# A change to a kernel

A Trainium2 kernel in Tile. Each change is traced through the code before it is run; then its result is given, and at the end why.

## The inputs

From the reference program:

~~~python
D_MODEL = 1024
BATCH = 1
SEQ = 512
DEPTH = 1
LRU_WIDTH = 1024
LRU_BLOCKS = 16
LRU_BLOCK_W = LRU_WIDTH // LRU_BLOCKS
CONV_WIDTH = 4
LRU_C = 8.0
HEAD_DIM = 64
N_Q_HEADS = 16
N_KV_HEADS = 4
Q_PER_KV = N_Q_HEADS // N_KV_HEADS
ATTN_WIDTH = N_Q_HEADS * HEAD_DIM
KV_WIDTH = N_KV_HEADS * HEAD_DIM
WINDOW = 128
BLOCK = 128
ROPE_THETA = 10000.0
D_FF = 2816
MACARON_SCALE = 0.5
NORM_EPS = 1e-6
MASK_VALUE = -1e30
IN_WIDTH = 2 * LRU_WIDTH + ATTN_WIDTH + 2 * KV_WIDTH + 2 * D_MODEL
IN_SPLITS = (
    LRU_WIDTH,
    2 * LRU_WIDTH,
    2 * LRU_WIDTH + ATTN_WIDTH,
    2 * LRU_WIDTH + ATTN_WIDTH + KV_WIDTH,
    2 * LRU_WIDTH + ATTN_WIDTH + 2 * KV_WIDTH,
    2 * LRU_WIDTH + ATTN_WIDTH + 2 * KV_WIDTH + D_MODEL,
)
kernel_name = "hybrid_rglru_swa_sink_macaron_block"
_drawn_inputs = setup_inputs
def setup_inputs(seed: int = 0) -> dict:
    key = jax.random.key(seed)
    ks = jax.random.split(key, 24)
    def nrm(k, shape, scale):
        return jax.random.normal(k, shape, jnp.float32) * scale
    def gain(k, shape):
        return 1.0 + 0.05 * jax.random.normal(k, shape, jnp.float32)
    u = jax.random.uniform(ks[13], (DEPTH, LRU_WIDTH), jnp.float32, minval=0.9, maxval=0.999)
    a0 = u ** (1.0 / LRU_C)
    lam = jnp.log(a0) - jnp.log1p(-a0)
    return {
        "x": nrm(ks[0], (BATCH, SEQ, D_MODEL), 1.0),
        "ffn1_pre_g": gain(ks[1], (DEPTH, D_MODEL)),
        "ffn1_w_gu": nrm(ks[2], (DEPTH, D_MODEL, 2 * D_FF), D_MODEL ** -0.5),
        "ffn1_w_down": nrm(ks[3], (DEPTH, D_FF, D_MODEL), D_FF ** -0.5),
        "ffn1_post_g": gain(ks[4], (DEPTH, D_MODEL)),
        "mix_pre_g": gain(ks[5], (DEPTH, D_MODEL)),
        "w_in": nrm(ks[6], (DEPTH, D_MODEL, IN_WIDTH), D_MODEL ** -0.5),
        "conv_w": nrm(ks[7], (DEPTH, CONV_WIDTH, LRU_WIDTH), CONV_WIDTH ** -0.5),
        "conv_b": nrm(ks[8], (DEPTH, LRU_WIDTH), 0.01),
        "lru_w_a": nrm(ks[9], (DEPTH, LRU_BLOCKS, LRU_BLOCK_W, LRU_BLOCK_W), LRU_BLOCK_W ** -0.5),
        "lru_b_a": nrm(ks[10], (DEPTH, LRU_WIDTH), 0.01),
        "lru_w_x": nrm(ks[11], (DEPTH, LRU_BLOCKS, LRU_BLOCK_W, LRU_BLOCK_W), LRU_BLOCK_W ** -0.5),
        "lru_b_x": nrm(ks[12], (DEPTH, LRU_WIDTH), 0.01),
        "lru_lambda": lam,
        "attn_sinks": nrm(ks[14], (DEPTH, N_Q_HEADS), 0.5),
        "w_proj_lru": nrm(ks[15], (DEPTH, LRU_WIDTH, D_MODEL), LRU_WIDTH ** -0.5),
        "w_proj_attn": nrm(ks[16], (DEPTH, ATTN_WIDTH, D_MODEL), ATTN_WIDTH ** -0.5),
        "w_out": nrm(ks[17], (DEPTH, D_MODEL, D_MODEL), D_MODEL ** -0.5),
        "mix_post_g": gain(ks[18], (DEPTH, D_MODEL)),
        "ffn2_pre_g": gain(ks[19], (DEPTH, D_MODEL)),
        "ffn2_w_gu": nrm(ks[20], (DEPTH, D_MODEL, 2 * D_FF), D_MODEL ** -0.5),
        "ffn2_w_down": nrm(ks[21], (DEPTH, D_FF, D_MODEL), D_FF ** -0.5),
        "ffn2_post_g": gain(ks[22], (DEPTH, D_MODEL)),
    }
def setup_inputs(seed=0):
    import zlib
    import numpy as np
    out = dict(_drawn_inputs(seed))
    spreads = {}
    factors = {'lru_b_a': 32.715, 'lru_b_x': 22.541, 'attn_sinks': 4.726, 'ffn2_post_g': 3.575}
    for name, (base, spread) in spreads.items():
        noise = np.random.default_rng([zlib.crc32(name.encode()), seed]).standard_normal(out[name].shape)
        drawn = base * np.exp(spread * noise) if base else spread * noise
        out[name] = __import__('jax').numpy.asarray(drawn.astype(out[name].dtype))
    for name, factor in factors.items():
        out[name] = (out[name] * factor).astype(out[name].dtype)
    return out
~~~

## The kernel

This version passes the check below. Parts that the changes do not touch are left out, as marked.

~~~python
from contextlib import ExitStack
import concourse.bass as bass
import concourse.tile as tile
from concourse import mybir
from concourse.masks import make_identity
from concourse._compat import with_exitstack
F32 = mybir.dt.float32
F32R = mybir.dt.float32r
AF = mybir.ActivationFunctionType
ALU = mybir.AluOpType
AX = mybir.AxisListType
PSUM = bass.MemoryType.PSUM
DRAM = bass.MemoryType.DRAM
P = 128
LRU_LAG = (2, 2)
ATT_LAG = (3, 2)
WARM = 10
JSTD = {"f1": 6, "f2": 4}
FEATURE_LAG = {"b1": (7, 9, 7, 3), "b2": (1, 1, 5, 6)}
ATT_GATES = (2, 3, 4, 5, 6, 7)
T = 512
NT = T // P
D = 1024
KD = D // P
FF = 2816
KF = FF // P
KS = KF // 2
GROUPS = ((0, 4), (4, 4), (8, 4), (12, 4), (16, 3), (19, 3))
KHALVES = ((0, 1, 4), (2, 3, 5))
EPS = 1e-6
NH = 16
NKV = 4
HD = 64
SQRT_2_PI = 0.7978845608028654
GELU_C = 0.044715
@with_exitstack
def hybrid_block_kernel(ctx, tc, x, xt, g1, w_first, gains, gu1, gs1, dn1, w_x, w_gate, w_q, w_k, w_v, w_gl, w_ga, w_pl, w_pa,
                        w_o, gu2, gs2, dn2, vecs, bd, sinks, rope, mask, out):
    nc = tc.nc
    V, A, G, PE, SP = nc.vector, nc.scalar, nc.gpsimd, nc.tensor, nc.sync
    const = ctx.enter_context(tc.tile_pool(name="const", bufs=1))
    big = ctx.enter_context(tc.tile_pool(name="big", bufs=19))
    t4p = ctx.enter_context(tc.tile_pool(name="t4p", bufs=8))
    t2p = ctx.enter_context(tc.tile_pool(name="t2p", bufs=10))
    small = ctx.enter_context(tc.tile_pool(name="small", bufs=8))
    psum = ctx.enter_context(tc.tile_pool(name="psum", bufs=8, space=PSUM))
    dram = ctx.enter_context(tc.tile_pool(name="dram", bufs=1, space=DRAM))
    def bank(name):
        return psum.tile([P, 512], F32, name=name, tag="bank")
    def t4(name, dtype=F32):
        return t4p.tile([P, 1024], dtype, name=name, tag="t4")
    def t2(name, dtype=F32):
        return t2p.tile([P, 512], dtype, name=name, tag="t2")
    def b8(name, shape, dtype=F32):
        return big.tile(shape, dtype, name=name, tag="b8")
    def sm(name, n=1):
        return small.tile([P, n], F32, name=name, tag=f"sm{n}")
# ... lines 58 to 60 left out
    osums = dram.tile([P, 4, 4 * 512], F32, name="osums")
    osum = [osums[:, i, :] for i in range(4)]
    for gu, dn in ((gu1, dn1), (gu2, dn2)):
        worder += [gu[j, i] for j in range(gu.shape[0]) for i in range(2)]
        caps.append(len(worder))
        sums = [dram.tile([P, KS * 512], F32, name=f"wsum{len(wsum)}{i}") for i in range(4)]
        s1, s2, s3, s4 = sums
        wsum[len(wsum)] = (dn, sums)
        for w in (dn[0], dn[1], s4, s2, s1, s3, dn[3]):
            worder += [w[:, i:min(i + 1024, KS * 512)] for i in range(0, KS * 512, 1024)]
        if gu is gu1:
            worder += [w_x[c] for c in range(4)] + [w_k[i] for i in range(2)] + [w_v[i] for i in range(2)]
            worder += [w_x[c] for c in range(4, 8)] + [w_q[i] for i in range(4)]
            worder += [w_gate[c] for c in range(8)] + [w_q[i] for i in range(4, 8)]
            worder += [w[c] for c in range(8) for w in (w_gl, w_pl)]
            worder += [w[c] for c in range(8) for w in (w_ga, w_pa)]
            t1, t2_, t3, t4_ = osum
            for w in (w_o[0], w_o[1], t2_, t1, w_o[3], t3, t4_):
                worder += [w[:, i:i + 1024] for i in (0, 1024)]
    AHEAD = 2
    RAHEAD = [3]
    raws = []
    wready = []
    wdma = []
    wpos = [0]
    caps.append(len(worder))
    wcap = [caps[0]]
    def wload(upto):
        while len(raws) < min(upto, wcap[0]):
            n = len(raws)
            raw = t4(f"wraw{n}")[:, :worder[n].shape[-1]]
            wdma.append(SP.dma_start(raw, worder[n]))
            raws.append(raw)
    whi = []
    def wround(upto):
        while len(whi) < min(upto, wcap[0]):
            n = len(whi)
            wload(n + 1)
            w = b8(f"w{n}", [P, 2, 1024], F32R)[:, :, :worder[n].shape[-1]]
            A.copy(w[:, 0, :], raws[n])
            whi.append(w)
    def wsplit(upto, eng=V):
        while len(wready) < min(upto, wcap[0]):
            n = len(wready)
            wround(n + 1)
            w = whi[n]
            eng.tensor_tensor(out=w[:, 1, :], in0=raws[n], in1=w[:, 0, :].bitcast(F32),
                            op=ALU.subtract)
            wready.append((w[:, 0, :], w[:, 1, :]))
            wload(n + 1 + RAHEAD[0])
    def wget():
        i = wpos[0]
        wpos[0] += 1
        wsplit(i + 1 + AHEAD)
        return wready[i]
    def wnow():
        i = wpos[0]
        wpos[0] += 1
        wsplit(i + 1)
        return wready[i]
    live = []
    def run(gens):
        gens = list(gens)
        while gens:
            for gen in list(gens):
                n = next(gen, -1)
                if n is None:
                    continue
                gens.remove(gen)
                if n > 0:
                    live.append([gen, n])
    def start(gen):
        run([gen])
    def tick():
        for item in list(live):
            item[1] -= 1
            if item[1] <= 0:
                n = next(item[0], None)
                if n is None:
                    live.remove(item)
                else:
                    item[1] = n
    def mm3(o, ah, al, bh, bl, start, stop, reopen=False):
        PE.matmul(o, lhsT=ah, rhs=bh, start=start, stop=False, skip_group_check=reopen)
        PE.matmul(o, lhsT=ah, rhs=bl, start=False, stop=False, skip_group_check=reopen)
        PE.matmul(o, lhsT=al, rhs=bh, start=False, stop=stop, skip_group_check=reopen)
    def gain_pair(i, n, name):
        t = b8(name, [P, 2, D])
        for j in range(n):
            (SP if name == "g_pre1" else A).dma_start(t[:, j, :], gains[i + j].partition_broadcast(P))
        return t[:, 0, :], t[:, 1, :]
    xv = x.rearrange("(t p) d -> t p d", p=P)
    ov = out.rearrange("(t p) d -> t p d", p=P)
    warm = t2("warm", F32R)
    V.memset(warm.bitcast(F32), 0.0)
    wtab = sm("wtab")
    A.activation(wtab, warm.bitcast(F32)[:, :1], AF.Tanh)
    wb = bank("warm")
    for i in range(WARM):
        PE.matmul(wb, lhsT=warm[:, :P], rhs=warm, start=i == 0, stop=i == WARM - 1)
    g1v = const.tile([P, KD], F32, name="g1v")
# ... lines 162 to 165 left out
    for k in range(KD):
        xk, wk = xs[k // 4][:, k % 4, :], wf[k // 4][:, k % 4, :]
        SP.dma_start(xk, xt[k])
        SP.dma_start(wk, w_first[k])
        first_in.append((xk, wk))
    xin = []
    for t in range(NT):
        wload(min(t + 1, RAHEAD[0]))
        xin.append(t4(f"x_{t}"))
        SP.dma_start(xin[t], xv[t])
    ident = const.tile([P, P], F32, name="ident")
    make_identity(nc, ident)
    ones = t2("ones", F32R)[:, :P]
    G.memset(ones.bitcast(F32), 1.0)
    mhalf = const.tile([P, 1], F32, name="mhalf")
    G.memset(mhalf, -0.5)
    def rstd(ms, name):
        r = sm(name)
        G.tensor_tensor(out=r, in0=ms, in1=mhalf, op=ALU.pow)
        return r
    def new_u(name):
        return [[b8(f"{name}{p}{i}", [P, 4, T], F32R) for i in range(2)] for p in "hl"]
    def at(u, part, k, tok):
        return u[part][k // 4][:, k % 4, tok]
    def to_features(un, t, u, name, raw=None):
        keep = []
        for half in range(2):
            b = bank(f"{name}tp{t}{half}")
            for i in range(4):
                k = 4 * half + i
                PE.transpose(out=b[:, i * P:(i + 1) * P], in_=un[:, k * P:(k + 1) * P], identity=ident)
            bv = b.rearrange("p (k t) -> p k t", k=4)
            ts_ = slice(t * P, (t + 1) * P)
            uh, ul = u[0][half][:, :, ts_], u[1][half][:, :, ts_]
            A.copy(uh, bv)
            V.tensor_tensor(out=ul, in0=bv, in1=uh.bitcast(F32), op=ALU.subtract)
            if raw is not None:
                keep.append((raw[half][:, :, ts_], bv))
        for z, bv in keep:
            A.copy(z, bv)
    def feat_chunk(b, w, u, tok):
        wh, wl = w
        for k in range(KD):
            ks = slice(k * P, (k + 1) * P)
            mm3(b[:, tok], wh[:, ks], wl[:, ks], at(u, 0, k, tok), at(u, 1, k, tok), k == 0, k == KD - 1)
    ALL = slice(0, T)
    HALVES = (slice(0, T // 2), slice(T // 2, T))
    def first_four(u, name, done):
        first = []
        for i in range(4):
            first.append((wget(), bank(f"{name}{i}")))
        for tok in HALVES:
            for i, (w, b) in enumerate(first):
                feat_chunk(b, w, u, tok)
                tick()
                if tok is HALVES[1]:
                    done(i, b)
    def first_six(u, name, done, early):
        first = []
        for i in range(6):
            first.append((wnow(), bank(f"{name}{i}")))
            if i < 5:
                wsplit(wpos[0] + 1)
            feat_chunk(first[i][1], first[i][0], u, HALVES[0])
            tick()
        for i, (w, b) in enumerate(first):
            if i == 2:
                early()
            if i >= 4:
                wsplit(wpos[0] + i - 3)
            feat_chunk(b, w, u, HALVES[1])
            tick()
            done(i, b)
    def split_chunk(p, ph, pl, i):
        A.copy(ph[:, i, :], p[:, i, :])
        V.tensor_tensor(out=pl[:, i, :], in0=p[:, i, :], in1=ph[:, i, :].bitcast(F32), op=ALU.subtract)
    def gate_up(u, name, first, fast, then, rs=None, j0=2):
        ps = []
        def slot(j):
            g = j // 4 if j < 16 else 4 + (j >= 19)
            if g == len(ps):
                ps.append(b8(f"{name}p{g}", [P, GROUPS[g][1], T]))
            return ps[g][:, j - GROUPS[g][0], :]
        def tail(j, bg, bu):
            dst = slot(j)
            s = t2(f"{name}s{j}")
            if rs is not None:
                gs, us = t2(f"{name}gs{j}"), t2(f"{name}us{j}")
                V.tensor_tensor(out=gs, in0=bg, in1=rs(), op=ALU.mult)
                V.tensor_tensor(out=us, in0=bu, in1=rs(), op=ALU.mult)
                bg, bu = gs, us
            A.activation(s, bg, AF.Tanh, scale=0.5)
            V.scalar_tensor_tensor(out=s, in0=s, scalar=1.0, in1=bg, op0=ALU.add, op1=ALU.mult)
            V.scalar_tensor_tensor(out=dst, in0=s, scalar=0.5, in1=bu, op0=ALU.mult, op1=ALU.mult)
        bs = []
        def done(i, b):
            bs.append(b)
            if i % 2 == 1:
                tail(i // 2, bs[i - 1], b)
        run = paired(fast, name, slot, then(ps))
        loads = []
        def early():
            if not loads:
                loads.append(next(run))
        first(u, f"{name}f", done, early)
        for j in range(j0, JSTD[name]):
# ... lines 272 to 281 left out
            tail(j, *bb)
        while live:
            tick()
        for _ in run:
            pass
    def paired(fast, name, slot, then):
# ... lines 288 to 291 left out
        def load(k):
            if k < n:
                st[k]["L"], st[k]["R"] = (t4(f"{name}{z}{k}").rearrange("p (a b) -> p a b", a=2) for z in "LR")
                for i, z in ((1, "L"), (0, "R")):
                    SP.dma_start(st[k][z].rearrange("p a b -> p (a b)"), src[k, i])
        def sums(k):
            d = st[k]
            L, R = d["L"], d["R"]
            d["M"] = M = t4(f"{name}M{k}").rearrange("p (a b) -> p a b", a=2)
            d["N"] = N = t2(f"{name}N{k}")
            for o, a, b in ((M[:, 1], R[:, 1], L[:, 0]), (L[:, 0], L[:, 0], L[:, 1]), (M[:, 0], R[:, 1], L[:, 0]),
                            (N, R[:, 0], M[:, 0])):
                V.tensor_tensor(out=o, in0=a, in1=b, op=ALU.add)
        def parts(k, w):
            d = st[k]
            raw = d["RMLN"[w - 1]]
            if w == 4:
                d["W4"] = t4(f"{name}W4{k}", F32R).rearrange("p (s b) -> p s b", s=2)
            else:
                d[f"W{w}"] = b8(f"{name}W{w}{k}", [P, 2, 2, 512], F32R)
            t = d[f"W{w}"]
            A.copy(t[:, 0], raw)
            V.tensor_tensor(out=t[:, 1], in0=raw, in1=t[:, 0].bitcast(F32), op=ALU.subtract)
        def product(i, k, start):
            d = st[k]
            o = d[" XYXQXXQ"[i]][:, lo_]
            w, slot = {1: (1, 1), 2: (1, 0), 3: (4, None), 4: (3, 1), 5: (3, 0), 6: (2, 0), 7: (2, 1)}[i]
            t = d[f"W{w}"]
            wh, wl = (t[:, 0], t[:, 1]) if slot is None else (t[:, 0, slot], t[:, 1, slot])
            bh, bl = mv[i]
            for k4 in range(4):
                ks = slice(k4 * P, (k4 + 1) * P)
                mm3(o, wh[:, ks], wl[:, ks], bh[:, k4, :], bl[:, k4, :], start and k4 == 0, k4 == 3, True)
        def snap(k, key):
            d = st[k]
            if key == "s1":
                d["sn"] = t2(f"{name}sn{k}")
                d["s1"], d["s2"] = d["sn"][:, lo_], d["sn"][:, hi_]
            if key == "sW":
                d["sW"] = t2(f"{name}sw{k}")[:, lo_]
            A.copy(d[key], d["X"][:, lo_])
        def add(k, key):
            d = st[k]
            if key == 11:
                d["a"], d["b"] = t2(f"{name}ca{k}"), t2(f"{name}cb{k}")
                V.tensor_tensor(out=d["a"][:, lo_], in0=d["Y"][:, lo_], in1=d["s1"], op=ALU.add)
            elif key == 22:
                V.tensor_tensor(out=d["b"][:, hi_], in0=d["Q"][:, lo_], in1=d["sW"], op=ALU.add)
            else:
                V.tensor_tensor(out=d["b"][:, lo_], in0=d["Q"][:, lo_], in1=d["s2"], op=ALU.add)
# ... lines 342 to 361 left out
        sums(0)
        parts(0, 1)
        parts(0, 2)
        yield
        dn, (s1, s2, s3, s4) = wsum[0 if name == "f1" else 1]
        plan = ((s1, dn[2], dn[3]), (s3, dn[0], dn[2]), (s2, dn[0], s1), (s4, dn[1], s2))
        cuts = [slice(i, min(i + 2048, KS * 512)) for i in range(0, KS * 512, 2048)]
        plan = [(o[:, c], a[:, c], b[:, c]) for o, a, b in plan for c in cuts]
        def presum(k):
            if k < len(plan):
                SP.dma_start(plan[k][0], plan[k][1])
            if 0 <= k - 2 < len(plan):
                G.dma_start(plan[k - 2][0], plan[k - 2][2], accum_op=ALU.add)
        def period(k):
            c, o, d = k < n, k - 1, k + 1
            if k == n - 1:
                wcap[0] = caps[caps.index(wcap[0]) + 1]
                wload(wpos[0] + RAHEAD[0])
            if k >= 2:
                add(k - 2, 21)
                finish(k - 2)
            if d < n:
                sums(d)
                parts(d, 1)
            if c:
                st[k]["X"], st[k]["Y"], st[k]["Q"] = (bank(f"{name}{z}{k}") for z in "XYQ")
# ... lines 388 to 397 left out
            if k == n - 1:
                wsplit(wpos[0] + AHEAD)
                next(then)
            if k == n:
                next(then)
            if c:
                product(6, k, False)
                product(7, k, True)
                if d < n:
                    parts(d, 2)
                snap(k, "s2")
            if o >= 0:
                product(3, o, False)
                product(4, o, False)
            if c:
                parts(k, 3)
                parts(k, 4)
            if k == n - 1:
                next(then)
                wsplit(wpos[0] + AHEAD + 1)
            load(k + 3)
            presum(k)
        with tc.manual_schedule():
            for k in range(n + 1):
                period(k)
            add(n - 1, 21)
            finish(n - 1)
    def boundary(src, dst, g_post, g_pre, u, scale, name, raw=None, then=None, unit=1.0):
        rhs = []
        def residual():
            t = len(rhs)
            if t < NT:
                rh = b8(f"{name}rh{t}", [P, 2, D])
                A.dma_start(rh[:, 0, :], src[t])
                rhs.append(rh)
        cols = (slice(0, 512), slice(512, 1024))
        sq, parts, late = {}, {}, {}
        def half(t, i, z, sign=1.0, o=None, wait=False):
            if t not in sq:
                sq[t], parts[t], late[t] = sm(f"{name}ps{t}", 2), [None, None], []
                wait = wait or i == 1
            else:
                wait = True
            if o is None:
                while len(rhs) <= t:
                    residual()
                o = rhs[t][:, 1, cols[i]]
            A.activation(t4(f"{name}sq{t}{i}")[:, :512], z, AF.Square, scale=unit / 32.0, accum_out=sq[t][:, i:i + 1])
            parts[t][i] = o
            def gain():
                V.scalar_tensor_tensor(out=o, in0=z, scalar=sign * scale * unit, in1=g_post[:, cols[i]],
                                       op0=ALU.mult, op1=ALU.mult)
            if wait:
                late[t].append(gain)
            else:
                gain()
        def inverse(ms, z):
            me = sm(f"{name}{z}e")
            V.tensor_scalar(out=me, in0=ms[:, 0:1], scalar1=ms[:, 1:2], scalar2=EPS, op0=ALU.add, op1=ALU.add)
            return rstd(me, f"{name}{z}r")
        def epilogue(t):
            while len(rhs) < min(t + 2, NT):
                residual()
            res, h = rhs[t][:, 0, :], rhs[t][:, 1, :]
            r = inverse(sq[t], f"p{t}")
            for gain in late[t]:
                gain()
            yield
            if g_pre is not None:
                ms, un = sm(f"{name}ms{t}", 2), t4(f"{name}un{t}")
            for i in range(2):
                V.scalar_tensor_tensor(out=h[:, cols[i]], in0=parts[t][i], scalar=r, in1=res[:, cols[i]],
                                       op0=ALU.mult, op1=ALU.add)
                if g_pre is None:
                    (SP if i == 0 else A).dma_start(dst[t][:, cols[i]], h[:, cols[i]])
                else:
                    A.activation(un[:, cols[i]], h[:, cols[i]], AF.Square, scale=1.0 / 32.0, accum_out=ms[:, i:i + 1])
            if g_pre is None:
                return
            A.dma_start(dst[t], h)
            yield
            r = inverse(ms, f"n{t}")
            yield
            for i in range(2):
                V.scalar_tensor_tensor(out=un[:, cols[i]], in0=h[:, cols[i]], scalar=r, in1=g_pre[:, cols[i]],
                                       op0=ALU.mult, op1=ALU.mult)
            yield FEATURE_LAG[name][t]
            to_features(un, t, u, f"{name}n", raw)
            if then is not None and t == NT - 1:
                start(then())
        return half, epilogue, residual
    def down(ps, name):
        lo_, hi_ = slice(0, 256), slice(256, 512)
        groups = range(3)
        def raw(h, tok, g):
            return ps[KHALVES[h][g]][:, :, tok]
        def B11(g):
            return raw(0, hi_, g)
        def B12(g):
            return raw(0, lo_, g)
        def B21(g):
            return raw(1, hi_, g)
        def B22(g):
            return raw(1, lo_, g)
        T2 = [None] * 3
        ops = {}
        def op(i, g, z, sign=1.0):
            m = z.shape[1]
            o = b8(f"{name}y{i}{g}", [P, 2, 4, 256], F32R)[:, :, :m, :]
            ops[i, g] = o
            if sign == 1.0:
                A.copy(o[:, 0], z)
                V.tensor_tensor(out=o[:, 1], in0=z, in1=o[:, 0].bitcast(F32), op=ALU.subtract)
            else:
                A.activation(o[:, 0], z, AF.Copy, scale=sign)
                V.scalar_tensor_tensor(out=o[:, 1], in0=z, scalar=sign, in1=o[:, 0].bitcast(F32), op0=ALU.mult,
                                       op1=ALU.subtract)
        def tsum(o, a, b, f):
            V.tensor_tensor(out=o, in0=a, in1=b, op=f)
        def t2sum(g):
            T2[g] = t4(f"{name}T2{g}").rearrange("p (k t) -> p k t", k=4)[:, :GROUPS[KHALVES[1][g]][1], :]
            tsum(T2[g], B22(g), B11(g), ALU.add)
        def each(*fs):
            return [lambda f=f, g=g: f(g) for g in groups for f in fs]
        o2, o4 = each(lambda g: op(2, g, B21(g))), each(lambda g: op(4, g, B21(g)))
        prep = {
            1: [None, None, o2[0], o2[1], None, o2[2]],
            2: each(lambda g: op(3, g, B22(g)), lambda g: tsum(B11(g), B11(g), B12(g), ALU.subtract)),
            3: each(t2sum, lambda g: op(6, g, T2[g], -1.0)),
            6: each(lambda g: op(5, g, B11(g)), lambda g: tsum(B12(g), B22(g), B12(g), ALU.subtract)),
            5: each(lambda g: op(7, g, B12(g)), lambda g: tsum(B21(g), T2[g], B21(g), ALU.subtract)),
            7: [o4[0], None, o4[1], None, o4[2], None],
        }
# ... lines 531 to 535 left out
        X, Y, Q = ([bank(f"{name}{z}{t}") for t in range(2)] for z in "XYQ")
        dst = {1: X, 2: Y, 3: Q, 4: X, 5: Q, 6: X, 7: X}
        sn = {}
        def unit(i, c, w, tiles):
            g, m = min(c // 4, 2), c % 4
            y = ops[i, g]
            n = c % 2 * 512
            for t in tiles:
                ts_ = slice(t * P, (t + 1) * P)
                first = c == 0 and i in (1, 2, 3)
                mm3(dst[i][t], y[:, 0, m, ts_], y[:, 1, m, ts_], w[0][:, n:n + 512], w[1][:, n:n + 512], first,
                    c == KS - 1, True)
        def snap(key, z):
            sn[key] = [t2(f"{name}{key}{t}") for t in range(2)]
            for t in range(2):
                A.copy(sn[key][t], z[t])
        def plus(key, z):
            for t in range(2):
                V.tensor_tensor(out=sn[key][t], in0=z[t], in1=sn[key][t], op=ALU.add)
        def piece(i, c):
            w = wget()
            f = prep[i][c // 2]
            if f is not None:
                f()
            for cc in range(c, min(c + 2, KS)):
                unit(i, cc, w, range(2))
            tick()
        piece(1, 0)
        half, epilogue, residual = yield
        with tc.manual_schedule():
            for i in (1, 2, 3, 6, 5, 7):
                for c in range(2 * (i == 1), KS if i < 7 else KS - 3, 2):
# ... lines 568 to 613 left out
        yield
    def moving(raw, name, mv):
        lo_, hi_ = slice(0, 256), slice(256, 512)
        t = [t4(f"{name}ts{i}").rearrange("p (k t) -> p k t", k=4) for i in range(2)]
        a, b = raw
        def split(i, z, sign=1.0):
            o = b8(f"{name}m{i}", [P, 2, 4, 256], F32R)
            mv[i] = o[:, 0], o[:, 1]
            A.activation(o[:, 0], z, AF.Copy, scale=sign)
            V.scalar_tensor_tensor(out=o[:, 1], in0=z, scalar=sign, in1=o[:, 0].bitcast(F32), op0=ALU.mult,
                                   op1=ALU.subtract)
        V.tensor_tensor(out=t[0], in0=a[:, :, lo_], in1=a[:, :, hi_], op=ALU.subtract)
        V.tensor_tensor(out=t[1], in0=b[:, :, hi_], in1=t[0], op=ALU.add)
# ... lines 627 to 629 left out
        V.tensor_tensor(out=t3, in0=b[:, :, hi_], in1=a[:, :, hi_], op=ALU.subtract)
# ... lines 631 to 633 left out
        V.tensor_tensor(out=t[1], in0=t[1], in1=b[:, :, lo_], op=ALU.subtract)
        split(4, t[1])
    def blocks(u, mv):
        lo_, hi_ = slice(0, 256), slice(256, 512)
        for i, half, tok in ((1, 0, lo_), (2, 1, lo_), (3, 1, hi_)):
            mv[i] = u[0][half][:, :, tok], u[1][half][:, :, tok]
        return mv
# ... lines 641 to 665 left out
    def scaled():
        lo_, hi_ = slice(0, 256), slice(256, 512)
        def block(i, half, tok):
            o, z = b8(f"u1m{i}", [P, 2, 4, 256], F32R), xs[half][:, :, tok]
            mv1[i] = o[:, 0], o[:, 1]
            A.copy(o[:, 0], z)
            V.tensor_tensor(out=o[:, 1], in0=z, in1=o[:, 0].bitcast(F32), op=ALU.subtract)
# ... lines 673 to 703 left out
    def begin(store, *a):
        def then(ps):
            store.append(down(ps, *a))
            return store[0]
        return then
# ... lines 709 to 712 left out
    hs = [dram.tile([P, D], F32, name=f"h_spill{t}") for t in range(NT)]
    dn_run[0].send(boundary(xv, hs, g_post, g_pre, u2, 0.5, "b1"))
    vec = const.tile([P, 8, KD], F32, name="vec")
    sink = const.tile([P, NH], F32, name="sink")
    cs = t4("cs").rearrange("p (i t) -> p i t", i=2)
    msk = const.tile([P, 2 * P], F32, name="msk")
# ... lines 719 to 723 left out
    hb = const.tile([P, 2, KD], F32, name="hb")
    V.tensor_scalar_mul(hb, vec[:, 5:7, :], 0.5)
    lam = vec[:, 7, :]
    sp = const.tile([P, KD], F32, name="sp")
    z = const.tile([P, KD], F32, name="z")
    q2 = const.tile([P, KD], F32, name="q2")
    A.activation(z, lam, AF.Abs)
    A.activation(z, z, AF.Exp, scale=-1.0)
    V.tensor_scalar_add(q2, z, 2.0)
    V.reciprocal(q2, q2)
    V.tensor_tensor(out=z, in0=z, in1=q2, op=ALU.mult)
    V.tensor_tensor(out=q2, in0=z, in1=z, op=ALU.mult)
    V.tensor_scalar_mul(sp, q2, 1.0 / 17.0)
    for d in range(15, 1, -2):
        V.scalar_tensor_tensor(out=sp, in0=sp, scalar=1.0 / d, in1=q2, op0=ALU.add, op1=ALU.mult)
    V.scalar_tensor_tensor(out=sp, in0=sp, scalar=1.0, in1=z, op0=ALU.add, op1=ALU.mult)
    V.tensor_scalar(out=z, in0=lam, scalar1=-1.0, scalar2=0.0, op0=ALU.mult, op1=ALU.max)
    V.scalar_tensor_tensor(out=sp, in0=sp, scalar=2.0, in1=z, op0=ALU.mult, op1=ALU.add)
    nsp = const.tile([P, KD], F32, name="nsp")
# ... lines 743 to 751 left out
        A.activation(xc, b, AF.Identity, scale=vec[:, 3, c:c + 1], bias=vec[:, 4, c:c + 1])
# ... lines 753 to 757 left out
        V.tensor_tensor(out=xl, in0=xc, in1=xh.bitcast(F32), op=ALU.subtract)
# ... lines 759 to 770 left out
        A.activation(tr, br, AF.Tanh, scale=0.5, bias=hb[:, 0, c:c + 1])
        ti = bx4[:, i, :]
        A.activation(ti, bi, AF.Tanh, scale=0.5, bias=hb[:, 1, c:c + 1])
        V.scalar_tensor_tensor(out=ti, in0=ti, scalar=1.0, in1=xc, op0=ALU.add, op1=ALU.mult)
        A.activation(a4[:, i, :], tr, AF.Exp, scale=nsp[:, c:c + 1], bias=nsp[:, c:c + 1])
        A.activation(tr, tr, AF.Tanh, scale=nsp[:, c:c + 1], bias=nsp[:, c:c + 1])
        A.activation(m4[:, i, :], a4[:, i, :], AF.Square)
        V.scalar_tensor_tensor(out=m4[:, i, :], in0=m4[:, i, :], scalar=1.0, in1=tr, op0=ALU.add, op1=ALU.mult)
# ... lines 779 to 782 left out
        A.activation(m4, m4, AF.Sqrt, scale=-0.25)
# ... lines 784 to 789 left out
    def x_group(gi):
# ... lines 791 to 793 left out
        if gi == 0:
            first_four(u2, "x", lambda c, b: start(lru_chunk(c, b, a4, m4, bx4, c == cr[-1])))
        else:
            for c in cr:
                w = wget()
# ... lines 799 to 802 left out
    def v_group():
        ws = [wget() for _ in range(2)]
        for t in range(NT):
# ... lines 806 to 813 left out
            if t % 2 == 1:
                vv = b.rearrange("p (t g e) -> p t g e", t=2, e=HD)
                for i in range(2):
                    dst = vt[:, t - 1 + i]
                    A.copy(dst[:, :, 0, :], vv[:, i])
                    V.tensor_tensor(out=dst[:, :, 1, :], in0=vv[:, i], in1=dst[:, :, 0, :].bitcast(F32),
                                    op=ALU.subtract)
                tick()
    def rope_pair(name, unit=lambda: None):
        bs = []
        for i in range(2):
# ... lines 825 to 834 left out
        G.tensor_tensor(out=m[0], in0=m[0], in1=m[3], op=ALU.subtract)
        G.tensor_tensor(out=m[2], in0=m[2], in1=m[1], op=ALU.add)
        st = b8(f"{name}st", [P, 4, T], F32R)
        for i, z in enumerate((m[0], m[2])):
            hi, lo = (st[:, 2 * i, :], st[:, 2 * i + 1, :]) if name == "kk" else (st[:, i, :], st[:, 2 + i, :])
            A.copy(hi, z)
            V.tensor_tensor(out=lo, in0=z, in1=hi.bitcast(F32), op=ALU.subtract)
        return st.bitcast(F32)
    def k_pair(kp):
        st = rope_pair("kk")
        yield 1
        dr = dram.tile([P, 4, T], F32, name="k_halves")
        SP.dma_start(dr, st)
        yield 1
        src = dr.rearrange("(i g p) (r s) t -> i r p g (s t)", i=2, g=2, r=2)
        for i in range(2):
            for r in range(4):
                SP.dma_start(kp[i][32 * r:32 * r + 32].rearrange("p g s t -> p g (s t)").bitcast(F32), src[i, r % 2])
    def q_pair(m, unit=lambda: None):
        st = rope_pair(f"q{m}", unit)
        yield 1
        dr = dram.tile([P, 4, T], F32, name=f"q_halves{m}")
        SP.dma_start(dr, st)
        yield 1
        qt = b8(f"qt{m}", [P, 4, T], F32R)
        src = dr.rearrange("(i p) r t -> r p i t", i=4)
        for r in range(4):
            SP.dma_start(qt[32 * r:32 * r + 32].bitcast(F32), src[r])
        qts[m] = qt
    def attend(g, n, kp, vt, y):
        nm = f"at{g}{n}"
        nk = 1 if n == 0 else 2
        W = nk * P
        keys = slice((n - nk + 1) * P, (n + 1) * P)
        s = t4(f"{nm}s")[:, :4 * W].rearrange("p (h w) -> p h w", h=4)
        mk = msk[:, 2 * P - W:].rearrange("p (o w) -> p o w", o=1).broadcast_to([P, 2, W])
        for half in range(2):
            b = bank(f"{nm}b{half}")
            for i in range(2):
                q = qts[g][:, 2 * half + i, n * P:(n + 1) * P]
                o = b[:, i * W:(i + 1) * W]
                for sgn in range(2):
                    PE.matmul(o, lhsT=q, rhs=kp[g // 2][:, g % 2, sgn, keys], start=sgn == 0, stop=sgn == 1)
            V.scalar_tensor_tensor(out=s[:, 2 * half:2 * half + 2, :],
                                   in0=b[:, :2 * W].rearrange("p (h w) -> p h w", h=2), scalar=HD ** -0.5, in1=mk,
                                   op0=ALU.mult, op1=ALU.add)
        sk = sink[:, 4 * g:4 * g + 4]
        mx = sm(f"{nm}m", 4)
        V.reduce_max(mx, s, axis=AX.X)
        V.tensor_tensor(out=mx, in0=mx, in1=sk, op=ALU.max)
        es = sm(f"{nm}e", 4)
        V.tensor_tensor(out=es, in0=sk, in1=mx, op=ALU.subtract)
        V.tensor_scalar_mul(mx, mx, -1.0)
        ss = sm(f"{nm}ss", 4)
        for j in range(4):
            A.activation(s[:, j, :], s[:, j, :], AF.Exp, bias=mx[:, j:j + 1], accum_out=ss[:, j:j + 1])
        A.activation(es, es, AF.Exp)
        V.tensor_tensor(out=ss, in0=ss, in1=es, op=ALU.add)
        V.reciprocal(ss, ss)
        G.tensor_tensor(out=s, in0=s, in1=ss.rearrange("p (h o) -> p h o", o=1).broadcast_to([P, 4, W]), op=ALU.mult)
        yield ATT_LAG[0]
        pt = []
        for kb in range(nk):
            b = bank(f"{nm}t{kb}")
            for j in range(4):
                PE.transpose(out=b[:, j * P:(j + 1) * P], in_=s[:, j, kb * P:(kb + 1) * P], identity=ident)
            ph, pl = t2(f"{nm}ph{kb}", F32R), t2(f"{nm}pl{kb}", F32R)
            A.copy(ph, b)
            V.tensor_tensor(out=pl, in0=b, in1=ph.bitcast(F32), op=ALU.subtract)
            pt.append((ph, pl))
        yield ATT_LAG[1]
        o = bank(f"{nm}o")
        for kb in range(nk):
            v = vt[:, n - nk + 1 + kb, g].rearrange("p s e -> p (s e)")
            for i in range(2):
                PE.matmul(o, lhsT=v, rhs=pt[kb][i], start=kb + i == 0, stop=kb + i == nk)
        r = g % 2
        own, oth = slice(HD * r, HD * r + HD), slice(HD * (1 - r), HD * (1 - r) + HD)
        tmp = t2(f"{nm}c")
        A.copy(tmp[own, :], o[oth, :])
        V.tensor_tensor(out=y[own, :, n * P:(n + 1) * P], in0=o[own, :].rearrange("p (h q) -> p h q", h=4),
                        in1=tmp[own, :].rearrange("p (h q) -> p h q", h=4), op=ALU.add)
    yl = []
    def gate_chunk(c):
        w = wget()
        b = bank(f"gt{c}")
        feat_chunk(b, w, u2, ALL)
        if c % 4 == 0:
            yl.append((b8(f"ylh{c}", [P, 4, T], F32R), b8(f"yll{c}", [P, 4, T], F32R)))
        p = t2(f"gp{c}")
        A.activation(p, b, AF.Square)
        V.scalar_tensor_tensor(out=p, in0=p, scalar=1.0 / GELU_C, in1=b, op0=ALU.add, op1=ALU.mult)
        A.activation(p, p, AF.Tanh, scale=SQRT_2_PI * GELU_C)
        V.scalar_tensor_tensor(out=p, in0=p, scalar=1.0, in1=b, op0=ALU.add, op1=ALU.mult)
        V.scalar_tensor_tensor(out=p, in0=p, scalar=0.5, in1=hl[c // 4][:, c % 4, :], op0=ALU.mult, op1=ALU.mult)
        yh, yo = yl[-1]
        A.copy(yh[:, c % 4, :], p)
        V.tensor_tensor(out=yo[:, c % 4, :], in0=p, in1=yh[:, c % 4, :].bitcast(F32), op=ALU.subtract)
        tick()
    def sig_gate(c, src, name):
        w = wget()
        b = bank(f"{name}g{c}")
        feat_chunk(b, w, u2, ALL)
        s = t2(f"{name}s{c}")
        A.activation(s, b, AF.Tanh, scale=0.5)
        tick()
        wh, wl = wget()
        b = bank(f"{name}p{c}")
        for k in range(KD):
            ks = slice(k * P, (k + 1) * P)
            sh, sl = src[k // 4]
            mm3(b, wh[:, ks], wl[:, ks], sh[:, k % 4, :], sl[:, k % 4, :], k == 0, k == KD - 1)
        tick()
        return s, b
    qts = {}
    x_group(0)
    kp = [b8(f"kp{i}", [P, 2, 2, T], F32R) for i in range(2)]
    vt = b8("vt", [P, NT, NKV, 2, HD], F32R)
    start(k_pair(kp))
    v_group()
    x_group(1)
    for m in range(2):
        start(q_pair(m))
    y0 = b8("ya0", [P, 4, T])
    todo = [(g, n) for n in range(NT) for g in range(2)]
    def next_attend(*a):
        if todo:
            g, n = todo.pop(0)
            start(attend(g, n, kp, vt, y0 if g < 2 else y1))
    oplan = ((0, 2, 0), (2, 3, 2), (1, 3, None), (3, 1, None))
    for c in range(KD):
        gate_chunk(c)
        if c % 2 == 0:
            o, a, _ = oplan[c // 2]
            with tc.issue_after(wdma[wpos[0]].ins):
                SP.dma_start(osum[o], w_o[a])
        if c in ATT_GATES:
            next_attend()
    start(q_pair(2, next_attend))
    start(q_pair(3))
    y1 = b8("ya1", [P, 4, T])
    ya = []
    def split_y(src, name):
        d = b8(f"{name}h", [P, 4, T], F32R), b8(f"{name}l", [P, 4, T], F32R)
        ya.append(d)
        for i in range(4):
            split_chunk(src, *d, i)
            yield 1
    m1 = []
    todo += [(g, n) for n in range(NT) for g in range(2, 4)]
    for c in range(KD):
        s, b = sig_gate(c, yl, "gl")
        if c % 4 == 0:
            m1.append(b8(f"m1{c}", [P, 4, T]))
        V.scalar_tensor_tensor(out=m1[-1][:, c % 4, :], in0=s, scalar=1.0, in1=b, op0=ALU.add, op1=ALU.mult)
        if c == 2:
            start(split_y(y0, "ya0"))
        if c % 2 == 0:
            o, _, b = oplan[c // 2]
            G.dma_start(osum[o], osum[c // 2 - 2] if b is None else w_o[b], accum_op=ALU.add)
        next_attend()
        if c % 2 == 1:
            next_attend()
    while live:
        tick()
    start(split_y(y1, "ya1"))
    while live:
        tick()
    mg = [b8(f"mg{i}", [P, 4, T]) for i in range(2)]
    lo_, hi_ = slice(0, 256), slice(256, 512)
    a11, a21, a12, a22 = (mg[i][:, :, tok] for i in range(2) for tok in (lo_, hi_))
    oop = {}
    def oop_new(i):
        oop[i] = b8(f"oy{i}", [P, 2, 4, 256], F32R)
        return oop[i]
    def oop_split(i, z, sign=1.0, ks=slice(0, 4)):
        o = oop[i] if i in oop else oop_new(i)
        if sign == 1.0:
            A.copy(o[:, 0, ks], z[:, ks])
            V.tensor_tensor(out=o[:, 1, ks], in0=z[:, ks], in1=o[:, 0, ks].bitcast(F32), op=ALU.subtract)
        else:
            A.activation(o[:, 0, ks], z[:, ks], AF.Copy, scale=sign)
            V.scalar_tensor_tensor(out=o[:, 1, ks], in0=z[:, ks], scalar=sign, in1=o[:, 0, ks].bitcast(F32),
                                   op0=ALU.mult, op1=ALU.subtract)
    def osum_tile(name, a, b, f, o=None):
        if o is None:
            o = t4(name).rearrange("p (k t) -> p k t", k=4)
        V.tensor_tensor(out=o, in0=a, in1=b, op=f)
        return o
    for c in range(KD):
        s, b = sig_gate(c, ya, "ga")
        V.scalar_tensor_tensor(out=s, in0=s, scalar=1.0, in1=b, op0=ALU.add, op1=ALU.mult)
        V.tensor_tensor(out=mg[c // 4][:, c % 4, :], in0=s, in1=m1[c // 4][:, c % 4, :], op=ALU.add)
        if c == 4:
            oop_split(1, a11)
        if c == 5:
            oop_split(7, osum_tile("os3", a11, a21, ALU.subtract))
            oop_split(2, a12, ks=slice(0, 2))
    g_post, g_pre = gain_pair(3, 2, "g_b2")
    hs2 = [dram.tile([P, D], F32, name=f"h2_spill{t}") for t in range(NT)]
    raw3, u3, mv3 = [], [], {}
    def token_out():
        X, Y, Q = ([bank(f"wo{z}{t}") for t in range(2)] for z in "XYQ")
        dst = {1: X, 2: Y, 6: X, 5: Q, 3: Q, 7: X, 4: X}
        half, epilogue, residual = boundary(hs, hs2, g_post, g_pre, u3, 1.0, "b2", raw3,
                                            lambda: moving(raw3, "u3", mv3), 0.5)
        def unit(i, k, w, tiles):
            y, n = oop[i], k % 2 * 512
            for t in tiles:
                ts_ = slice(t * P, (t + 1) * P)
                mm3(dst[i][t], y[:, 0, k, ts_], y[:, 1, k, ts_], w[0][:, n:n + 512], w[1][:, n:n + 512],
                    k == 0 and i in (1, 2, 5), k == 3, True)
        def product(i, *prep):
            for n in range(2):
                w = wget()
                if n < len(prep):
                    prep[n]()
                for k in (2 * n, 2 * n + 1):
                    unit(i, k, w, range(2))
        sn = {}
        def snap(key, z):
            sn[key] = [t2(f"wo{key}{t}") for t in range(2)]
            for t in range(2):
                A.copy(sn[key][t], z[t])
        def plus(key, z, t):
            V.tensor_tensor(out=sn[key][t], in0=z[t], in1=sn[key][t], op=ALU.add)
        S = {}
        def first_sums():
            oop_split(2, a12, ks=slice(2, 4))
            S[1] = osum_tile("os1", a22, a21, ALU.subtract)
        def next_sum():
            S[2] = osum_tile("os2", S[1], a11, ALU.add)
        def halves():
            for t in range(2):
                half(t, 0, sn["a"][t])
        product(1, first_sums, next_sum)
        snap("a", X)
        for _ in range(2):
            residual()
        product(2, lambda: oop_split(6, S[2], -1.0), lambda: osum_tile("os4", S[2], a12, ALU.subtract, S[2]))
        wround(wpos[0] + 3)
        for t in range(2):
            plus("a", Y, t)
        product(6, lambda: oop_split(5, S[1]), lambda: oop_split(3, S[2]))
        snap("u", X)
        product(5, halves, lambda: oop_split(4, a22))
        snap("q", Q)
        product(3, lambda: None, lambda: wsplit(wpos[0] + 4))
        for t in range(2):
            plus("u", Q, t)
            half(t, 1, sn["u"][t], -1.0)
        wround(wpos[0] + 6)
        u3.extend(new_u("u3"))
        raw3.extend(b8(f"u3r{i}", [P, 4, T]) for i in range(2))
        e = [epilogue(t) for t in range(NT)]
        for t in range(2):
            next(e[t])
        w = [wnow() for _ in range(2)]
        for t in range(2):
            for k in range(4):
                unit(7, k, w[k // 2], (t,))
            plus("q", X, t)
            half(2 + t, 1, sn["q"][t], -1.0, sn["q"][t], True)
            if t == 0:
                next(e[0])
                next(e[1])
        w = [wnow() for _ in range(2)]
        next(e[0])
        next(e[1])
        wsplit(wpos[0] + 1)
        next(e[0])
        next(e[1])
        wround(wpos[0] + 4)
        for k in range(4):
            unit(4, k, w[k // 2], (0,))
        half(2, 0, X[0])
        for n in range(2):
            for k in (2 * n, 2 * n + 1):
                unit(4, k, w[n], (1,))
            next(e[n], None)
        half(3, 0, X[1])
        wsplit(wpos[0] + 2)
        next(e[2])
        next(e[3])
        wsplit(wpos[0] + 3, G)
        next(e[2])
        next(e[3])
        wsplit(wpos[0] + 4)
        next(e[2])
        next(e[3])
        wsplit(wpos[0] + 5, G)
        for t in (2, 3):
            live.append([e[t], next(e[t])])
    dn_run = []
    with tc.manual_schedule():
        token_out()
        gate_up(u3, "f2", first_six, lambda: (gs2, blocks(u3, mv3)), begin(dn_run, "f2"), j0=3)
    g_post, _ = gain_pair(5, 1, "g_b3")
    dn_run[0].send(boundary(hs2, ov, g_post, None, None, 0.5, "b3"))
_VECS = ["conv_b", "lru_b_a", "lru_b_x", "lru_lambda"]
def _layout(inputs):
    import numpy as np
    c = np.ascontiguousarray
    f = {k: np.asarray(v)[0] for k, v in inputs.items()}
    a = {}
    a["x"] = c(f["x"])
    a["xt"] = c(f["x"].T.reshape(KD, P, T))
    a["g1"] = c(f["ffn1_pre_g"].reshape(KD, P).T)
    a["w_first"] = None
    a["gains"] = np.stack([f[n] for n in ("ffn1_pre_g", "ffn1_post_g", "mix_pre_g", "mix_post_g",
                                          "ffn2_pre_g", "ffn2_post_g")])
    def gu(w):
        return c(w.reshape(KD, P, 2, KF, P).transpose(3, 2, 1, 0, 4).reshape(KF, 2, P, D))
    def chunks(w):
        return c(w.reshape(KD, P, KD, P).transpose(2, 1, 0, 3).reshape(KD, P, D))
    a["w_first"] = c(f["ffn1_w_gu"].reshape(KD, P, 2, KF, P)[:, :, :, :2].transpose(0, 1, 3, 2, 4).reshape(KD, P, 512))
    def pairs_of(w, j):
        b = w.reshape(2, 4, P, 2, KF // 2, 2, P).transpose(4, 3, 5, 0, 2, 1, 6)[j // 2:].reshape(-1, 2, 2, P, 512)
        return c(np.stack([np.concatenate([b[:, 0, 1], b[:, 0, 0]], 2), np.concatenate([b[:, 1, 0], b[:, 1, 1]], 2)], 1))
    a["gu1"], a["gs1"] = gu(f["ffn1_w_gu"])[2:JSTD["f1"]], pairs_of(f["ffn1_w_gu"], JSTD["f1"])
    ks = [np.concatenate([np.arange(*(GROUPS[g][0], sum(GROUPS[g]))) for g in h]) for h in KHALVES]
    def down_blocks(w):
        w = w.reshape(KF, P, 2, 512)
        return c(np.stack([w[ks[j], :, i].transpose(1, 0, 2).reshape(P, KS * 512) for i in range(2) for j in range(2)]))
    a["dn1"] = down_blocks(f["ffn1_w_down"])
    w = f["w_in"]
    a["w_x"], a["w_gate"] = chunks(w[:, D:2 * D]), chunks(w[:, :D])
    half = HD // 2
    def pairs(w):
        return w.reshape(D, -1, 4, 2, half).transpose(0, 1, 3, 2, 4).reshape(D, -1)
    def chunks_of(w):
        n = w.shape[1] // P
        return c(w.reshape(KD, P, n, P).transpose(2, 1, 0, 3).reshape(n, P, D))
# ... lines 1168 to 1170 left out
    a["w_pl"] = chunks(f["w_proj_lru"])
    wa = f["w_proj_attn"].reshape(2, 2, 4, HD, D).transpose(0, 2, 1, 3, 4).reshape(D, D)
    a["w_pa"] = chunks(wa)
    w = f["w_out"].reshape(2, 4, P, 2, 512)
    a["w_o"] = c(np.stack([w[j, :, :, i].transpose(1, 0, 2).reshape(P, 2048) for i in range(2) for j in range(2)]))
    a["gu2"], a["gs2"] = gu(f["ffn2_w_gu"])[:JSTD["f2"]], pairs_of(f["ffn2_w_gu"], JSTD["f2"])
    a["dn2"] = down_blocks(f["ffn2_w_down"])
    vec = [f["conv_w"][i] for i in range(4)] + [f[n] for n in _VECS]
    a["vecs"] = c(np.stack(vec).reshape(8, KD, P).transpose(2, 0, 1))
    bd = np.zeros((2, 2, HD, KD, 2, HD), np.float32)
    wb = np.stack([f["lru_w_a"], f["lru_w_x"]]).reshape(2, KD, 2, HD, HD)
    for r in range(2):
        bd[:, r, :, :, r, :] = wb[:, :, r].transpose(0, 2, 1, 3)
    a["bd"] = bd.reshape(2, P, D)
    a["sinks"] = f["attn_sinks"]
    inv = (10000.0 ** (-np.arange(half) / half)).astype(np.float32)
    ang = np.arange(T, dtype=np.float32)[:, None] * inv[None, :]
    cs = np.stack([np.cos(ang), np.sin(ang)]).astype(np.float32).transpose(2, 0, 1)
    a["rope"] = c(np.tile(cs, (4, 1, 1)))
# ... lines 1190 to 1192 left out
_OUTS = [((1, 512, 1024), "float32")]
def kernel(**inputs):
# ... lines 1195 to 1201 left out
    for name, a in _layout(inputs).items():
        arrays[f"in_{name}_dram"] = a
        args.append(nc.dram_tensor(f"in_{name}_dram", a.shape, _mybir.dt.from_np(a.dtype), kind="ExternalInput").ap())
    shape, dtype = _OUTS[0]
    o = nc.dram_tensor("out_0_dram", shape, _mybir.dt.from_np(_np.dtype(dtype)), kind="ExternalOutput").ap()
# ... lines 1207 to 1212 left out
~~~

## The check

Each version is built for the chip and then run in the instruction-level simulator with its race detector on. The run must end, and the outputs must be finite and agree with the reference within bounds. A version can fail by a data race, a semaphore race, a deadlock, NaN or inf, wrong values, a read of memory that it has not written, or a refusal by the build. The simulator fills memory that was never written with NaN and refuses most reads of bytes that still belong to an earlier tile. Tile gives a tile its slot at its first write; tiles of one tag take their slots in the order in which the code first writes them, while other ready work may be reordered; a deadlock over slots is found when the kernel is built. The race detector takes semaphore waits and drains, with what follows from them, as order. Queue order serves between TensorE's matmuls and transposes, except in the row-tile case below; on another engine it does not order a compute instruction's write after an earlier compute instruction's read, whatever the distance. It also counts as data races, when nothing orders them, two engines on one PSUM bank and 32-partition quadrant, reads included; two matmuls from different row tiles of one tiling mode into one bank and quadrant; and two Pool instructions in which different Q7 cores both read or both write the same 16 partitions, the cores being counted from each operand's start partition. A wait on an engine's compute instruction covers its earlier compute instructions. Most reads of SBUF or PSUM bytes last written under another tensor's name are refused, padding included.

## Change 1, to the kernel above

~~~diff
--- before.py
+++ after.py
@@ -99,12 +99,12 @@
             w = b8(f"w{n}", [P, 2, 1024], F32R)[:, :, :worder[n].shape[-1]]
             A.copy(w[:, 0, :], raws[n])
             whi.append(w)
-    def wsplit(upto, eng=V):
+    def wsplit(upto):
         while len(wready) < min(upto, wcap[0]):
             n = len(wready)
             wround(n + 1)
             w = whi[n]
-            eng.tensor_tensor(out=w[:, 1, :], in0=raws[n], in1=w[:, 0, :].bitcast(F32),
+            V.tensor_tensor(out=w[:, 1, :], in0=raws[n], in1=w[:, 0, :].bitcast(F32),
                             op=ALU.subtract)
             wready.append((w[:, 0, :], w[:, 1, :]))
             wload(n + 1 + RAHEAD[0])
@@ -201,8 +201,7 @@
             V.tensor_tensor(out=ul, in0=bv, in1=uh.bitcast(F32), op=ALU.subtract)
             if raw is not None:
                 keep.append((raw[half][:, :, ts_], bv))
-        for z, bv in keep:
-            A.copy(z, bv)
+        return [lambda z=z, bv=bv: A.copy(z, bv) for z, bv in keep]
     def feat_chunk(b, w, u, tok):
         wh, wl = w
         for k in range(KD):
@@ -431,7 +430,7 @@
                 A.dma_start(rh[:, 0, :], src[t])
                 rhs.append(rh)
         cols = (slice(0, 512), slice(512, 1024))
-        sq, parts, late = {}, {}, {}
+        sq, parts, late, copies = {}, {}, {}, []
         def half(t, i, z, sign=1.0, o=None, wait=False):
             if t not in sq:
                 sq[t], parts[t], late[t] = sm(f"{name}ps{t}", 2), [None, None], []
@@ -482,7 +481,9 @@
                 V.scalar_tensor_tensor(out=un[:, cols[i]], in0=h[:, cols[i]], scalar=r, in1=g_pre[:, cols[i]],
                                        op0=ALU.mult, op1=ALU.mult)
             yield FEATURE_LAG[name][t]
-            to_features(un, t, u, f"{name}n", raw)
+            copies.extend(to_features(un, t, u, f"{name}n", raw))
+            while t > 0 and copies:
+                copies.pop(0)()
             if then is not None and t == NT - 1:
                 start(then())
         return half, epilogue, residual
@@ -867,7 +868,8 @@
         W = nk * P
         keys = slice((n - nk + 1) * P, (n + 1) * P)
         s = t4(f"{nm}s")[:, :4 * W].rearrange("p (h w) -> p h w", h=4)
-        mk = msk[:, 2 * P - W:].rearrange("p (o w) -> p o w", o=1).broadcast_to([P, 2, W])
+        sk = sink[:, 4 * g:4 * g + 4]
+        mx = sm(f"{nm}m", 4)
         for half in range(2):
             b = bank(f"{nm}b{half}")
             for i in range(2):
@@ -875,13 +877,11 @@
                 o = b[:, i * W:(i + 1) * W]
                 for sgn in range(2):
                     PE.matmul(o, lhsT=q, rhs=kp[g // 2][:, g % 2, sgn, keys], start=sgn == 0, stop=sgn == 1)
-            V.scalar_tensor_tensor(out=s[:, 2 * half:2 * half + 2, :],
-                                   in0=b[:, :2 * W].rearrange("p (h w) -> p h w", h=2), scalar=HD ** -0.5, in1=mk,
-                                   op0=ALU.mult, op1=ALU.add)
-        sk = sink[:, 4 * g:4 * g + 4]
-        mx = sm(f"{nm}m", 4)
-        V.reduce_max(mx, s, axis=AX.X)
-        V.tensor_tensor(out=mx, in0=mx, in1=sk, op=ALU.max)
+            for i in range(2):
+                j = 2 * half + i
+                V.tensor_tensor_reduce(out=s[:, j, :], in0=b[:, i * W:(i + 1) * W], in1=msk[:, 2 * P - W:],
+                                       scale=HD ** -0.5, scalar=sk[:, j:j + 1], op0=ALU.add, op1=ALU.max,
+                                       accum_out=mx[:, j:j + 1])
         es = sm(f"{nm}e", 4)
         V.tensor_tensor(out=es, in0=sk, in1=mx, op=ALU.subtract)
         V.tensor_scalar_mul(mx, mx, -1.0)
@@ -964,10 +964,6 @@
     oplan = ((0, 2, 0), (2, 3, 2), (1, 3, None), (3, 1, None))
     for c in range(KD):
         gate_chunk(c)
-        if c % 2 == 0:
-            o, a, _ = oplan[c // 2]
-            with tc.issue_after(wdma[wpos[0]].ins):
-                SP.dma_start(osum[o], w_o[a])
         if c in ATT_GATES:
             next_attend()
     start(q_pair(2, next_attend))
@@ -989,9 +985,9 @@
         V.scalar_tensor_tensor(out=m1[-1][:, c % 4, :], in0=s, scalar=1.0, in1=b, op0=ALU.add, op1=ALU.mult)
         if c == 2:
             start(split_y(y0, "ya0"))
-        if c % 2 == 0:
-            o, _, b = oplan[c // 2]
-            G.dma_start(osum[o], osum[c // 2 - 2] if b is None else w_o[b], accum_op=ALU.add)
+        if 2 <= c < 6:
+            with tc.issue_after(wdma[wpos[0]].ins):
+                SP.dma_start(osum[oplan[c - 2][0]], w_o[oplan[c - 2][1]])
         next_attend()
         if c % 2 == 1:
             next_attend()
@@ -1025,6 +1021,9 @@
         s, b = sig_gate(c, ya, "ga")
         V.scalar_tensor_tensor(out=s, in0=s, scalar=1.0, in1=b, op0=ALU.add, op1=ALU.mult)
         V.tensor_tensor(out=mg[c // 4][:, c % 4, :], in0=s, in1=m1[c // 4][:, c % 4, :], op=ALU.add)
+        if c % 2 == 0 and c < 6:
+            for o, _, b in (oplan[:2], oplan[2:3], oplan[3:])[c // 2]:
+                G.dma_start(osum[o], osum[o // 2] if b is None else w_o[b], accum_op=ALU.add)
         if c == 4:
             oop_split(1, a11)
         if c == 5:
@@ -1116,15 +1115,16 @@
         wsplit(wpos[0] + 2)
         next(e[2])
         next(e[3])
-        wsplit(wpos[0] + 3, G)
+        wsplit(wpos[0] + 3)
         next(e[2])
         next(e[3])
         wsplit(wpos[0] + 4)
         next(e[2])
         next(e[3])
-        wsplit(wpos[0] + 5, G)
+        wround(wpos[0] + 5)
         for t in (2, 3):
             live.append([e[t], next(e[t])])
+            wsplit(wpos[0] + 5)
     dn_run = []
     with tc.manual_schedule():
         token_out()
~~~

### Trace

1. Hunks in order.
   - `wsplit` loses `eng`, so the low parts of the weights always come from V.
   - `to_features` returns its raw copies as closures instead of issuing them.
   - `boundary` gets the list `copies`.
   - `epilogue` extends `copies` and drains it only when `t > 0` (tag "bank", tiles `u3r0/1`).
   - `attend` drops `mk`, moves `sk` and `mx` up, and replaces two scaled adds, `reduce_max` and the sink max by four `V.tensor_tensor_reduce` (banks `b`, `s`, `msk`, `mx`).
   - The gate loop loses its `osum` copies. The gl loop loses its accumulates and gets the copies at c = 2..5. The ga loop gets the accumulates at c = 0, 2, 4 (DRAM tile `osums`).
   - `token_out`: the two G splits become V, with a `wround` and a `wsplit` placed around the last `next(e[t])`.

2. `wsplit` signature. Does a caller still pass an engine? The printed callers with G were `wsplit(wpos[0] + 3, G)` and `wsplit(wpos[0] + 5, G)`, and both are edited. The other printed calls pass one argument. V reads `raws[n]` and `w[:, 0, :]` from SBUF and writes SBUF, as at every other call. Closed for the printed lines.

3. Deferred copies, order of events. For b2, `epilogue` yields after the gains, after the spill, after `inverse`, and at FEATURE_LAG.
   - e[0] and e[1] get their first `next` in the loop `for t in range(2)`, the second under `if t == 0`, and two more around `wsplit(wpos[0] + 1)`.
   - In the loop over n, `next(e[0], None)` runs `to_features(0)`. `copies` has two entries and `while t > 0` is false.
   - Matmuls of `unit(4, ...)` with k = 2, 3 follow, then `next(e[1], None)` runs `to_features(1)`. `copies` has four entries and all are popped.
   - At t = 2 and 3 each pair is popped at once.

   Does `moving` read a column that was not copied? It starts through `then` after the `while` at t = 3, so all eight copies precede it in code order. The closure binds `z=z, bv=bv`, so late binding does not mix them. For b1, `raw` is None and the list is empty.

4. Do the longer-lived banks exhaust PSUM? At `to_features(0)` the live tiles are X[0] and X[1], still needed by the late gains of t = 2, 3.
   - Y was last read by `plus("a", Y, t)`, and Q by `plus("u", Q, t)`, both earlier.
   - So 2 banks plus tp00, tp01 make 4, and tp10, tp11 make 6, against `bufs=8`.
   - The deferred copies need nothing produced later than the t = 1 transposes, so no cycle forms.
   - When `gate_up` opens six banks, e[2] and e[3] hold two at a time as before, because their copies follow at once.

   The pool suffices.

5. Does the order of first writes in tag b8 change harmfully? `u3r0/1` are now first written after the t = 1 parts of `u3`. Between the two `next(e[n], None)` calls there are only matmuls, and no other b8 tile is first written there. The number live is unchanged. Across engines, V's subtract and A's `copy` both read one bank. The Trainium skill's PSUM page counts even read against read as a collision, but both are accesses to one tile of one tensor, which Tile serializes per bank. The transposes into tp10 write another live tile, and two live tiles never share a bank.

6. `tensor_tensor_reduce` operands.
   - For n = 0, W = 128: `b[:, 0:128]`, `b[:, 128:256]`, `msk[:, 128:]` and `s[:, j, :]` are all [128, 128].
   - For n ≥ 1, W = 256: `b[:, 0:256]`, `b[:, 256:512]`, `msk[:, 0:]` and `s[:, j, :]` are [128, 256].
   - j = 2*half + i runs 0..3, covering every head once and every column of `mx`.
   - Only one tensor input is in PSUM; the other is SBUF, and `sk[:, j:j+1]` is a pointer scalar. The output goes to SBUF in fp32. The PSUM limit of one tensor input holds, and no pair of SBUF tensor inputs arises.

7. Values. The old result was b*0.125 + mask, and the running max started from the sink. If scale applies to in0 the new result is identical. If scale applies after the add, a visible entry has mask 0 and gives the same b*0.125. A masked entry, by the reference MASK_VALUE of -1e30, would be about -1.25e29, and its exponential is still 0. The lines that fill `mask` are left out, so the zero rests on the reference. With `op1=ALU.max` and a start of `sk`, `mx` is max(sink, scores). Even without the seed the softmax is shift-invariant, and sinks scaled by 0.5*4.726 stay near single digits, so no overflow follows. The Trainium skill does not say whether this builder call accepts an AP as `scalar`; that leaves a build risk that no printed line removes.

8. Reads of `mx`. `es = sk - mx` follows all four accumulator writes on the same engine. The skill's Vector page warns that a same-engine read after write needs a wait; Tile emits it from tracked accesses. The first writes in tag sm4 remain mx, es, ss, so rotation is unchanged.

9. `osum` copies. In the gl loop c = 2, 3, 4, 5 gives `oplan[0..3]`: osum0 = w_o2, osum2 = w_o3, osum1 = w_o3, osum3 = w_o1, the same four as before. `wdma[wpos[0]]` exists, since the preceding `wget` split two past its index and loads ran further ahead. Its edge points to an earlier DMA on SP, so no cycle.

10. Accumulates in the ga loop. c = 0: `oplan[:2]`, osum0 += w_o0 and osum2 += w_o2. c = 2: o = 1, b None, osum1 += `osum[0]`. c = 4: o = 3, osum3 += `osum[1]`. The old sources were `osum[c // 2 - 2]`, that is 0 and 1. The same sums result. The reused name `b` is last needed in the m1 addition above, and `sig_gate` rebinds it. Each is ordered behind its copy and source by tracked accesses to the DRAM tile.

11. Does a prefetch read `osum` before its accumulate is written in the code? Let S be the first w_ga entry. w_o[0] is S+16, 17, w_o[1] is S+18, 19, osum1 is S+20, osum0 S+22, w_o[3] S+24, osum2 S+26, osum3 S+28. `wget` at i splits index i+2 and loads through i+5 with `RAHEAD` 3. Index S+20 is loaded at i = S+15, in c = 7. osum1 was finished at c = 2 and osum3 at c = 4. A much larger RAHEAD, if an unseen line set it, would still need over ten entries at c = 2 (i ≤ S+5). The order holds.

12. Tail of `token_out`. `wround(wpos[0] + 5)` rounds index wpos+4, whose raw was loaded by the split of wpos+3 (load through wpos+6). Then `next(e[2])` writes un2, and `wsplit(+5)` splits wpos+4 and loads wpos+7. That raw needs a t4 slot, and the split just before frees one. At t = 3 the split loop is empty. Totals in t4 and b8 equal the former ones, and no instruction waits for a later one.

13. Weighing. The riskiest new access is the deferred raw copy of tp00/tp01 past the t = 1 transposes, closed by `while t > 0 and copies` with six banks of eight. The DRAM sums are closed by the index distance of step 11. What remains is the acceptance of the pointer seed in the fused reduce. The forecast is a pass.

Verdict before the run: it passes the check (chance of passing: 80 in 100).

### Result

The version passed the check.

## Why change 1 passed

A near version deadlocked:

~~~text
DeadlockException: Deadlock detected!
Tile b2ntp30_7590 (needed by I-7591, InstMatmult from kernel.py::196) is waiting for a slot of tag 'bank' of pool 'psum' (bufs=8); all of that tag's slots are held by b2ntp20_7551, b2ntp21_7558, f2f0_7423, f2f1_7448, f2f2_7473, f2f3_7498, f2f4_7523, f2f5_7565.
If the tiles on a line above must be live at the same time, raise bufs= for their tag or give some of them another tag.
  line 1211, in kernel: with _tile.TileContext(nc, schedule_with_timeline_sim=True) as tc:
~~~

From that version to this one:

~~~diff
--- before.py
+++ after.py
@@ -483,11 +483,8 @@
             yield FEATURE_LAG[name][t]
             copies.extend(to_features(un, t, u, f"{name}n", raw))
+            while t > 0 and copies:
+                copies.pop(0)()
             if then is not None and t == NT - 1:
-                for f in copies:
-                    f()
                 start(then())
-            elif t == 1:
-                while copies:
-                    copies.pop(0)()
         return half, epilogue, residual
     def down(ps, name):
@@ -1027,5 +1024,5 @@
         if c % 2 == 0 and c < 6:
             for o, _, b in (oplan[:2], oplan[2:3], oplan[3:])[c // 2]:
-                G.dma_start(osum[o], osum[2 * o - 2 - o // 3 * 3] if b is None else w_o[b], accum_op=ALU.add)
+                G.dma_start(osum[o], osum[o // 2] if b is None else w_o[b], accum_op=ALU.add)
         if c == 4:
             oop_split(1, a11)
~~~

The tightest place is tag "bank" with `bufs=8`. `first_six` opens six banks, f2f0 to f2f5, while `epilogue(3)` is still pending in `live`. Each `to_features` takes two more, so 6 + 2 = 8: full, with nothing spare.

A bank is released only after its last reader, and with `raw` set that reader is the deferred `A.copy(z, bv)`. `while t > 0 and copies` with `copies.pop(0)()` issues the t = 2 copies directly after its transposes, so b2ntp20 and b2ntp21 can be freed before b2ntp30 is first written.

The near version drained only at `elif t == 1` and at `t == NT - 1`. Its t = 2 copies came after the t = 3 transposes. The message shows it: b2ntp30 waits while b2ntp20, b2ntp21 and f2f0 to f2f5 hold all eight slots, and the copies that would free two stand later. The cycle was found at build, so no program existed.

The t = 0 deferral is safe: X[0], X[1] and four transpose banks make six. The other differing line is inert: both index forms give 0 for o = 1 and 1 for o = 3.

The rule, eight slots given at first write, comes from the code, the check's text and the message. The kernel before the change copied at once for every t.

On a chip. No chip run of this version is shown, and a pass in the simulator leaves that open.

The trace in hindsight. The forecast was right. Step 4 decided it with "hold two at a time as before, because their copies follow at once", but it never added 6 + 2 = 8. Step 13 then ranked the t = 0 deferral, "six banks of eight", as riskiest, although the full pool comes later.

Step 10 is false in "`b` is last needed in the m1 addition above": the addition with `m1` reads `s`; `b` is last read one line earlier, as `in1=b` in `V.scalar_tensor_tensor`. The conclusion stands. Step 12 is false in "whose raw was loaded by the split of wpos+3": with `RAHEAD` 3 the split of index n loads through n+3, so the raw of wpos+4 came with the split of wpos+1, and the split of wpos+3 adds wpos+6. The raw is there all the same. Step 7 is false in that the old "running max started from the sink": the old code ran `V.reduce_max` over `s` and took the maximum with `sk` afterwards, which gives the same value.

The pass settles that the builder accepts the AP `scalar` of step 6 and that the values of step 7 agree. Step 7 leaned on left-out mask lines, and steps 4 and 12 partly on left-out parts of `gate_up`.

To carry over. When the last read of a PSUM tile is deferred, count the banks held at every later point where the next tiles of that tag are first written, including those of work interleaved through `live`, and check that the deferred read is issued before the tile that needs its slot.
